# Hybrid recurrent and top-k attention block with squared-ReLU MLP and RMS norms

A Trainium2 kernel in raw Bass, and a series of changes to it. Each change is traced through the code, then its result is given.

The kernel streams weight units through two slots: `sp` loads `raw`, `act` copies it to `whi`, `dve` subtracts to get `wlo`, and `pe` multiplies the split pairs into the PSUM `stream` banks. The counts `raw_in`, `hi_ready`, `lo_ready` and `quarter` order these four steps, and `drained` tells `pe` when a `stream` bank may be written again. Around this stream run the first norm, the indexer with its top-k rounds, the recurrent branch, the attention heads, the output projection into `h` and a squared-ReLU MLP in eight groups. At the end `pool` multiplies most of `h` by `gfin`, the row factor `rs3` is applied, and `sp` stores each token row once its completion count is reached.

## The inputs

The reference program's inputs, by name, type and shape:

~~~text
x: float32 [1, 512, 2048]
norm_mix_g: float32 [1, 2048]
w_in: float32 [1, 2048, 10320]
conv_w: float32 [1, 4, 1024]
conv_b: float32 [1, 1024]
w_rg_r: float32 [1, 16, 64, 64]
b_rg_r: float32 [1, 1024]
w_rg_i: float32 [1, 16, 64, 64]
b_rg_i: float32 [1, 1024]
lru_lambda: float32 [1, 1024]
w_branch_rnn: float32 [1, 1024, 2048]
w_branch_attn: float32 [1, 1024, 2048]
w_out: float32 [1, 2048, 2048]
norm_mlp_g: float32 [1, 2048]
w_mlp_up: float32 [1, 2048, 8192]
w_mlp_down: float32 [1, 8192, 2048]
norm_final_g: float32 [2048]
~~~

## The kernel

This version passes the check below. Parts that the changes do not touch are left out, as marked.

~~~python
import numpy as np
import concourse.bass as bass
from concourse import mybir
F32 = mybir.dt.float32
F32R = mybir.dt.float32r
ACT = mybir.ActivationFunctionType
ALU = mybir.AluOpType
AX = mybir.AxisListType
P = 128
S = 512
D = 2048
RNN = D // 2
HEADS = 8
HD = 128
IDX_HEADS = 16
IDX_DIM = 64
D_FF = 4 * D
TOPK = min(256, S // 4)
LRU_C = 8.0
EPS = 1e-6
TT = S // P
KD = D // P
KR = RNN // P
PAD = 4
RXW = S + PAD
C_RX, C_RG, C_Q, C_K, C_V = 0, RNN, 2 * RNN, 3 * RNN, 4 * RNN
C_IQ = 5 * RNN
C_IK = C_IQ + IDX_HEADS * IDX_DIM
C_GA = C_IK + IDX_DIM + IDX_HEADS
C_GB = C_GA + D
IKW = IDX_DIM + IDX_HEADS
U_IQRX = 1
U_RG = U_IQRX + 16
U_GA = U_RG + 8
U_WR = U_GA + 16
U_HD = U_WR + 8
U_GB = U_HD + 24
U_WO = U_GB + 24
U_ML = U_WO + 16
MLP_GROUPS = 8
UNITS = U_ML + MLP_GROUPS * 16
B_IQRX = 1
B_RG = B_IQRX + 16
B_GA = B_RG + 8
B_WR = B_GA + 16
B_HD = B_WR + 16
B_GB = B_HD + 24
B_WO = B_GB + 32
B_ML = B_WO + 16
NEG = -3.0e38
CHUNK_W = [P * (t + 1) for t in range(TT)]
CHUNK_O = [sum(CHUNK_W[:t]) for t in range(TT)]
PACKED = sum(CHUNK_W)
PR_GMLP, PR_CW, PR_CB, PR_BR, PR_BI, PR_LAM = 0, 16, 48, 56, 64, 72
PR_ROWS = 80
LRU_DVE = ["conv0", "conv1", "conv2", "conv3", "asq", "var", "gated", "u", "scan", "y", "lo"]
LRU_ACT = ["r", "i", "a", "th", "mult", "hi"]
def lru_dve(i, step, j):
    return 2 * len(LRU_DVE) * i + 2 * LRU_DVE.index(step) + j + 1
def lru_act(i, step, j):
    return 2 * len(LRU_ACT) * i + 2 * LRU_ACT.index(step) + j + 1
class Semaphores:
    def __init__(self, nc):
        self.x_in = [nc.alloc_semaphore(f"x_in{t}") for t in range(TT)]
        self.gmix_in = nc.alloc_semaphore("gmix_in")
        self.ik_hi = nc.alloc_semaphore("ik_hi")
        self.ik_lo = nc.alloc_semaphore("ik_lo")
        self.iq_hi = nc.alloc_semaphore("iq_hi")
        self.kq_hi = nc.alloc_semaphore("kq_hi")
        self.fin_g = nc.alloc_semaphore("fin_g")
        self.fin_sum = nc.alloc_semaphore("fin_sum")
        self.par_in = nc.alloc_semaphore("par_in")
        self.g_in = nc.alloc_semaphore("g_in")
        self.ikd_in = nc.alloc_semaphore("ikd_in")
        self.bd_in = nc.alloc_semaphore("bd_in")
        self.h_in = nc.alloc_semaphore("h_in")
        self.out_st = nc.alloc_semaphore("out_st")
        self.ident_ok = nc.alloc_semaphore("ident_ok")
        self.zeros_ok = nc.alloc_semaphore("zeros_ok")
        self.mask_ok = nc.alloc_semaphore("mask_ok")
        self.par_t = nc.alloc_semaphore("par_t")
        self.par_ok = nc.alloc_semaphore("par_ok")
        self.lam_step = nc.alloc_semaphore("lam_step")
        self.x_ready = nc.alloc_semaphore("x_ready")
        self.xs_ready = nc.alloc_semaphore("xs_ready")
        self.ss_ready = nc.alloc_semaphore("ss_ready")
        self.root_table = nc.alloc_semaphore("root_table")
        self.rs_ready = nc.alloc_semaphore("rs_ready")
        self.feat_t = nc.alloc_semaphore("feat_t")
        self.feat_hi = nc.alloc_semaphore("feat_hi")
        self.feat_lo = nc.alloc_semaphore("feat_lo")
        self.hi_ready = nc.alloc_semaphore("hi_ready")
        self.lo_ready = nc.alloc_semaphore("lo_ready")
        self.quarter = nc.alloc_semaphore("quarter")
        self.drained = nc.alloc_semaphore("drained")
        self.iwt = nc.alloc_semaphore("iwt")
        self.iw_ok = nc.alloc_semaphore("iw_ok")
        self.idx_mm = nc.alloc_semaphore("idx_mm")
        self.relu_done = nc.alloc_semaphore("relu_done")
        self.acc_done = nc.alloc_semaphore("acc_done")
        self.topk_step = nc.alloc_semaphore("topk_step")
        self.sel_ok = nc.alloc_semaphore("sel_ok")
        self.lru_mm = nc.alloc_semaphore("lru_mm")
        self.lru_v = nc.alloc_semaphore("lru_v")
        self.lru_a = nc.alloc_semaphore("lru_a")
        self.scores_ready = nc.alloc_semaphore("scores_ready")
        self.biased = nc.alloc_semaphore("biased")
        self.negmax = nc.alloc_semaphore("negmax")
        self.exped = nc.alloc_semaphore("exped")
        self.recip = nc.alloc_semaphore("recip")
        self.normed = nc.alloc_semaphore("normed")
        self.p_t = nc.alloc_semaphore("p_t")
        self.pt_done = nc.alloc_semaphore("pt_done")
        self.v_t = nc.alloc_semaphore("v_t")
        self.vt_ok = nc.alloc_semaphore("vt_ok")
        self.av_ready = nc.alloc_semaphore("av_ready")
        self.yb_done = nc.alloc_semaphore("yb_done")
        self.yb_hi = nc.alloc_semaphore("yb_hi")
        self.yb_lo = nc.alloc_semaphore("yb_lo")
        self.mix_ok = nc.alloc_semaphore("mix_ok")
        self.mix_hi = nc.alloc_semaphore("mix_hi")
        self.mix_lo = nc.alloc_semaphore("mix_lo")
        self.ss2_ok = nc.alloc_semaphore("ss2_ok")
        self.rs2_ok = nc.alloc_semaphore("rs2_ok")
        self.mlp_hi = nc.alloc_semaphore("mlp_hi")
        self.mlp_sq = nc.alloc_semaphore("mlp_sq")
        self.mlp_lo = nc.alloc_semaphore("mlp_lo")
        self.fin_ss = nc.alloc_semaphore("fin_ss")
        self.fin_rs = nc.alloc_semaphore("fin_rs")
        self.fin_ok = nc.alloc_semaphore("fin_ok")
        self.raw_in = [nc.alloc_semaphore(f"raw_in{k}") for k in range(2)]
def hybrid_block(nc, x, g_mix, w_in, conv_w, conv_b, w_r, b_r, w_i, b_i, lam, w_br, w_ba, w_out,
                 g_mlp, w_up, w_down, g_fin, out):
    KB = 1024
    BASE = (nc.sbuf_base + 63) // 64 * 64
    def at(name, kb, shape, dt):
        return nc.alloc_sbuf_tensor_at(name, shape, dt, offset=BASE + int(kb * KB))
    raw = [at(f"raw{s}", 8 * s, [P, 2048], F32) for s in range(2)]
    whi = [at(f"whi{s}", 16 + 8 * s, [P, 2048], F32R) for s in range(2)]
    wlo = [at(f"wlo{s}", 32 + 8 * s, [P, 2048], F32R) for s in range(2)]
# ... lines 141 to 206 left out
    stream = [nc.alloc_psum_tensor(f"stream{b}", [P, S], F32) for b in range(4)]
    aux = [nc.alloc_psum_tensor(f"aux{b}", [P, S], F32) for b in range(4)]
# ... lines 209 to 219 left out
    def chunks(*tensors):
        return [t[:, k, 0:S] for t in tensors for k in range(t.shape[1])]
# ... lines 222 to 227 left out
    def four(t):
        return t[:].rearrange("p (k n) -> p k n", k=4)
    def eight(t):
        return t[:].rearrange("p (k n) -> p k n", k=8)
# ... lines 232 to 234 left out
    def _(sp):
        def load(n, slot, dst, src):
            if not isinstance(n, int) or n >= 2:
                sp.wait_ge(s.lo_ready, n - 1)
            sp.dma_start(dst, src).then_inc(raw_in[slot], 16)
        def blocks(n, cols, src, k0=0, units=4):
            for j in range(units):
                load(n + j, (U_IQRX + j) % 2, four(raw[(U_IQRX + j) % 2]),
                     src[:, k0 + 4 * j:k0 + 4 * j + 4, cols])
        sp.wait_ge(s.x_in[1], 16)
        load(0, 0, raw[0][:, 0:KD * IKW].rearrange("p (k n) -> p k n", k=KD),
             w_in_k[:, :, C_IK:C_IK + IKW])
        sp.wait_ge(s.x_in[TT - 1], 16)
        for i in range(2):
            blocks(U_IQRX + 8 * i, bass.ds(C_IQ + 512 * i, 512), w_in_k)
            blocks(U_IQRX + 8 * i + 4, bass.ds(C_RX + 512 * i, 512), w_in_k)
        with sp.Fori(0, 2) as i:
            blocks(U_RG + 4 * i, bass.ds(C_RG + 512 * i, 512), w_in_k)
        with sp.Fori(0, 4) as i:
# ... lines 254 to 268 left out
                blocks(U_ML + 16 * g + 4 * b, bass.ds(1024 * g + 512 * b, 512), w_up_k)
            for c in range(4):
                for kh in range(2):
                    j = 8 + 2 * c + kh
                    slot = (U_ML + j) % 2
                    load(U_ML + 16 * g + j, slot, four(raw[slot]),
                         w_down_k[:, bass.ds(8 * g + 4 * kh, 4), 512 * c:512 * c + 512])
        for t in range(TT):
            sp.wait_ge(s.fin_ok, 2 * t + 2)
            sp.dma_start(out_t[:, t], h[:, t]).then_inc(s.out_st, 16)
        sp.wait_ge(s.out_st, 16 * TT)
    @block.gpsimd
    def _(pool):
        pool.memset(ident[:], 0.0).then_inc(s.zeros_ok, 1)
        pool.memset(bd[:], 0.0).then_inc(s.zeros_ok, 1)
        pool.memset(eps, EPS).then_inc(s.zeros_ok, 1)
        for hh in range(HEADS):
            pool.memset(slopes[:, hh:hh + 1], 2.0 ** (-8.0 * (hh + 1) / HEADS)).then_inc(s.zeros_ok, 1)
        pool.wait_ge(s.zeros_ok, 3)
        pool.affine_select(out=ident[:], in_=ident[:], compare_op=ALU.not_equal, fill=1.0, base=0,
                           pattern=[[-1, P]], channel_multiplier=1).then_inc(s.ident_ok, 1)
        def load_bd(i):
            for j in range(2):
                for g, w in enumerate((w_r, w_i)):
                    for b in range(2):
                        pool.dma_start(bd[64 * b:64 * b + 64, j, g, 64 * b:64 * b + 64],
                                       w[0, bass.ds(4 * i + 2 * j + b, 1)].rearrange("a d e -> (a d) e")
                                       ).then_inc(s.bd_in, 16)
        load_bd(0)
        pool.wait_ge(s.feat_t, KD)
        pool.wait_ge(s.xs_ready, TT)
        pool.iota(dist[:], [[1, S]], base=0, channel_multiplier=-1,
                  allow_small_or_imprecise_dtypes=True).then_inc(s.mask_ok, 1)
        pool.memset(score[:], 0.0).then_inc(s.mask_ok, 1)
        pool.memset(rx[:, :, 0:PAD], 0.0).then_inc(s.mask_ok, 1)
        pool.wait_ge(s.mask_ok, 3)
        for t in range(1, TT):
            o = CHUNK_O[t] - P
            v = score[:, o:o + CHUNK_W[t]]
            pool.affine_select(out=v, in_=v, compare_op=ALU.is_ge, fill=NEG, base=P * t,
                               pattern=[[-1, CHUNK_W[t]]], channel_multiplier=1).then_inc(s.mask_ok, 1)
        pool.affine_select(out=abias[:, 0:P], in_=dist[:, 0:P], compare_op=ALU.is_ge, fill=NEG, base=0,
                           pattern=[[-1, P]], channel_multiplier=1).then_inc(s.mask_ok, 1)
        with pool.Fori(1, 4) as i:
            pool.wait_ge(s.lru_mm, 2 * i)
            load_bd(i)
        pool.wait_ge(s.quarter, 4 * U_WO)
        pool.wait_ge(s.mix_ok, 16)
        for i in range(4):
            if i:
                pool.wait_ge(s.drained, B_WO + 4 * i)
            pool.dma_start(h[:, :, 512 * i:512 * i + 512], x_t[:, :, 512 * i:512 * i + 512]).then_inc(s.h_in, 16)
        pool.wait_ge(s.ss2_ok, TT)
        pool.dma_start(gfin[:], g_fin.rearrange("(a d) -> a d", a=1).broadcast_to([P, D])).then_inc(s.g_in, 16)
        pool.wait_ge(s.g_in, 16)
        for c in range(3):
            for t in range(TT):
                pool.wait_ge(s.fin_ss, TT * c + t + 1)
                v = h[:, t, 512 * c:512 * c + 512]
                pool.tensor_tensor(v, v, gfin[:, 512 * c:512 * c + 512], ALU.mult).then_inc(s.fin_g, 1)
    @block.scalar
    def _(act):
        for t in range(TT):
            act.dma_start(xt[:, t], x_t[:, t]).then_inc(s.x_in[t], 16)
            if t == 0:
                act.dma_start(gmix[:], g_mix.broadcast_to([P, D])).then_inc(s.gmix_in, 16)
# ... lines 335 to 339 left out
        def hi(n, slot, landed, width=2048):
            act.wait_ge(raw_in[slot], 16 * landed)
            if not isinstance(n, int) or n >= 2:
                act.wait_ge(s.quarter, 4 * n - 4)
            nc.scalar.copy(whi[slot][:, 0:width], raw[slot][:, 0:width]).then_inc(s.hi_ready, 1)
        def next_hi(base, per, i, j):
            b = base + j + 1
            hi(b + per * i, b % 2, b // 2 + 1 + (per // 2) * i)
        act.wait_ge(s.zeros_ok, 3)
        nc.scalar.activation(small[:, 96:97], eps, ACT.Sqrt).then_inc(s.root_table, 1)
        def u_hi_part(t):
            for k in range(4):
                act.wait_ge(s.feat_t, 4 * t + k + 1)
                nc.scalar.copy(uhi[:, 4 * k:4 * k + 4, P * t:P * t + P],
                               aux[k][:].rearrange("p (c n) -> p c n", c=4)).then_inc(s.feat_hi, 1)
        for t in range(TT):
            act.wait_ge(s.x_in[t], 16)
            if t:
                act.wait_ge(s.ss_ready, t)
            nc.scalar.activation(junk1[:], xt[:, t], ACT.Square, accum_out=ss1[:, t:t + 1]).then_inc(s.ss_ready, 1)
            act.wait_ge(s.ss_ready, t + 1)
            nc.scalar.activation(ss1[:, t:t + 1], ss1[:, t:t + 1], ACT.Sqrt, bias=eps, scale=1.0 / D).then_inc(s.rs_ready, 1)
            if t:
                u_hi_part(t - 1)
# ... lines 364 to 367 left out
        act.wait_ge(s.lam_step, 2)
        nc.scalar.activation(sp_t[:, 1], sp_t[:, 0], ACT.Exp, scale=-1.0).then_inc(s.lam_step, 1)
        hi(1, 1, 1)
        act.wait_ge(s.quarter, 4)
        act.wait_ge(s.feat_lo, KD)
        nc.scalar.copy(ikw[0:IKW, :], stream[0][0:IKW, :]).then_inc(s.drained, 1)
        act.wait_ge(s.drained, 1)
        act.dma_start(ikd[IDX_DIM:2 * IDX_DIM, :], ikw[0:IDX_DIM, :]).then_inc(s.ikd_in, 16)
        nc.scalar.copy(ikhi[0:IDX_DIM, :], ikw[0:IDX_DIM, :]).then_inc(s.ik_hi, 1)
        act.wait_ge(s.iwt, 1)
        nc.scalar.activation(iwq[:], aux[0][:, 0:(TT - 1) * IKW].rearrange("p (t c) -> p t c", t=TT - 1)[:, :, IDX_DIM:IKW],
                             ACT.Copy, scale=IDX_DIM ** -0.5 * IDX_HEADS ** -0.5).then_inc(s.iw_ok, 1)
        act.wait_ge(s.ikd_in, 16)
        nc.scalar.copy(ikhi[IDX_DIM:P, :], ikd[IDX_DIM:P, :]).then_inc(s.ik_hi, 1)
        act.sem_inc(s.relu_done, 4)
        def relu_step(i, st):
            t = 1 + st % 3
            for hh in range(2):
                b = 2 * (st % 2) + hh
                act.wait_ge(s.acc_done, 24 * i + 2 * st + hh + 1)
                act.wait_ge(s.idx_mm, 24 * i + 2 * st + hh + 1)
                nc.scalar.activation(rbuf[:, b, 0:CHUNK_W[t]], aux[b][:, 0:CHUNK_W[t]], ACT.Relu).then_inc(s.relu_done, 1)
        with act.Fori(0, 2) as i:
            for j in range(8):
                next_hi(U_IQRX, 8, i, j)
                for q in range(4):
                    if j == 3:
                        act.wait_ge(s.quarter, 4 * (U_IQRX + 3) + q + 1 + 32 * i)
                        nc.scalar.copy(iqhi[:, q], stream[q][:]).then_inc(s.iq_hi, 1)
                    if j == 7:
                        act.wait_ge(s.quarter, 4 * (U_IQRX + 7) + q + 1 + 32 * i)
                        nc.scalar.copy(rx[:, bass.ds(4 * i + q, 1), PAD:RXW].rearrange("p a n -> p (a n)"), stream[q][:]).then_inc(s.drained, 1)
                    if j >= 4 and q < 3:
                        relu_step(i, 3 * (j - 4) + q)
# ... lines 402 to 436 left out
        def exp_of(H, j):
            act.wait_ge(s.negmax, 4 * H + 4)
            for t in range(TT):
                o = CHUNK_O[t]
                v = sm[:, j, o:o + CHUNK_W[t]]
                nc.scalar.activation(v, v, ACT.Exp, bias=smneg[:, 4 * j + t:4 * j + t + 1],
                                     accum_out=smsum[:, 4 * j + t:4 * j + t + 1]).then_inc(s.exped, 1)
        def pt_copy(H, banks=(2, 3, 4)):
            for b, (o, n) in enumerate(((0, 512), (512, 512), (1024, 256))):
                act.wait_ge(s.p_t, H + 1)
                nc.scalar.copy(pt[:, o:o + n], bank[banks[b]][:, 0:n]).then_inc(s.pt_done, 1)
        def vt_copy(p):
            for j in range(2):
                act.wait_ge(s.v_t, p + 1)
                nc.scalar.copy(vt[:, j], bank[5 + j][:].rearrange("p (t d) -> p t d", t=TT)).then_inc(s.vt_ok, 1)
        def yb_copy(p, j):
            act.wait_ge(s.av_ready, 2 * p + j + 1)
            dst = yb[:, 2 * p + j] if isinstance(p, int) else yb[:, bass.ds(2 * p + j, 1)].rearrange("p a n -> p (a n)")
            nc.scalar.copy(dst, bank[5 + j][:]).then_inc(s.yb_done, 1)
        def head_hi(p, j, dst, scale):
            for m in range(2):
                act.wait_ge(s.quarter, 4 * (U_HD + j) + 2 * m + 2 + 24 * p)
                nc.scalar.activation(dst[:, m], stream[m][:], ACT.Copy, scale=scale).then_inc(s.kq_hi, 1)
# ... lines 460 to 513 left out
        def v_hi_part(c0):
            for c in range(c0, c0 + 4):
                act.wait_ge(s.feat_t, KD + c + 1)
                nc.scalar.activation(v_hi[c], aux[c % 4][:], ACT.Copy,
                                     scale=par[:, PR_GMLP + c:PR_GMLP + c + 1]).then_inc(s.feat_hi, 1)
        with act.Fori(0, 3) as i:
            for j in range(4):
# ... lines 521 to 526 left out
        next_hi(U_WO, 4, 3, 3)
        act.wait_ge(s.quarter, 4 * U_ML)
        v_hi_part(8)
        def mlp(g, first, last):
            for b in range(2):
                for j in range(4):
                    next_hi(U_ML, 16, g, 4 * b + j)
                    if first and b == 0 and j == 0:
                        v_hi_part(12)
                    if first and b == 0 and j == 1:
                        for t in range(TT):
                            if t:
                                act.wait_ge(s.ss2_ok, t)
                            act.wait_ge(s.drained, B_ML)
                            nc.scalar.activation(junk2[:], h[:, t], ACT.Square,
                                                 accum_out=ss2[:, t:t + 1]).then_inc(s.ss2_ok, 1)
                for q in range(4):
                    act.wait_ge(s.quarter, 4 * (U_ML + 4 * b + 3) + q + 1 + 64 * g)
                    nc.scalar.activation(relu_h[:, q], stream[q][:], ACT.Relu).then_inc(s.drained, 1)
                for q in range(4):
                    act.wait_ge(s.mlp_sq, 8 * g + 4 * b + q + 1)
                    nc.scalar.copy(hidhi[:, 4 * b + q], sq_h[:, q]).then_inc(s.mlp_hi, 1)
            for c in range(4):
                for kh in range(2):
                    j = 8 + 2 * c + kh
                    if not (last and j == 15):
                        next_hi(U_ML, 16, g, j)
                if last:
                    for t in range(TT):
                        act.wait_ge(s.drained, B_ML + 24 * g + 8 + 4 * c + t + 1)
                        if c or t:
                            act.wait_ge(s.fin_ss, 4 * c + t)
                        nc.scalar.activation(finjunk[:], h[:, t, 512 * c:512 * c + 512], ACT.Square,
                                             accum_out=sq3[:, t, c:c + 1]).then_inc(s.fin_ss, 1)
                        if c == 3:
                            act.wait_ge(s.fin_sum, t + 1)
                            nc.scalar.activation(ss3[:, t:t + 1], ss3[:, t:t + 1], ACT.Sqrt, bias=eps,
                                                 scale=1.0 / D).then_inc(s.fin_rs, 1)
        mlp(0, True, False)
        with act.Fori(1, MLP_GROUPS - 1) as g:
            mlp(g, False, False)
        mlp(MLP_GROUPS - 1, False, True)
    @block.vector
    def _(dve):
        V = nc.vector
        def lo(n, slot, width=2048):
            dve.wait_ge(s.hi_ready, n + 1)
            V.tensor_tensor(wlo[slot][:, 0:width], raw[slot][:, 0:width], whi[slot][:, 0:width].bitcast(F32),
                            ALU.subtract).then_inc(s.lo_ready, 1)
        def next_lo(base, per, i, j):
            b = base + j + 1
            lo(b + per * i, b % 2)
        def u_lo_part(t):
            for k in range(4):
                dve.wait_ge(s.feat_hi, 4 * t + k + 1)
                part = ulo[:, 4 * k:4 * k + 4, P * t:P * t + P]
                V.tensor_tensor(part, aux[k][:].rearrange("p (c n) -> p c n", c=4),
                                uhi[:, 4 * k:4 * k + 4, P * t:P * t + P].bitcast(F32),
                                ALU.subtract).then_inc(s.feat_lo, 1)
        for t in range(TT):
            dve.wait_ge(s.rs_ready, t + 1)
            V.reciprocal(rs1[:, t:t + 1], ss1[:, t:t + 1]).then_inc(s.x_ready, 1)
            dve.wait_ge(s.x_ready, t + 1)
            dve.wait_ge(s.gmix_in, 16)
            V.scalar_tensor_tensor(out=xt[:, t], in0=xt[:, t], scalar=rs1[:, t:t + 1], in1=gmix[:],
# ... lines 592 to 599 left out
        def lam_op(ins):
            n_lam[0] += 1
            ins.then_inc(s.lam_step, 1)
            dve.wait_ge(s.lam_step, n_lam[0])
# ... lines 604 to 640 left out
        with dve.Fori(0, 2) as i:
            for j in range(8):
                next_lo(U_IQRX, 8, i, j)
                if j == 3:
                    for q in range(4):
                        dve.wait_ge(s.iq_hi, 4 * i + q + 1)
                        V.tensor_tensor(iqlo[:, q], stream[q][:], iqhi[:, q].bitcast(F32),
                                        ALU.subtract).then_inc(s.drained, 1)
                if j >= 4:
                    for q in range(3):
                        acc_step(i, 3 * (j - 4) + q)
        step = [0]
        def tk(ins):
            step[0] += 1
            ins.then_inc(s.topk_step, 1)
        dve.wait_ge(s.acc_done, 52)
        tk(V.tensor_copy(work[:], score[:]))
        for r in range(TOPK // 8):
            for t in range(1, TT):
                o, n = CHUNK_O[t] - P, CHUNK_W[t]
                dve.wait_ge(s.topk_step, step[0])
                tk(V.max(top8, work[:, o:o + n]))
                dve.wait_ge(s.topk_step, step[0])
                tk(V.match_replace(work[:, o:o + n], top8, work[:, o:o + n], NEG))
            if r % 2 == 1:
                n = U_RG + r // 2 + 1
                lo(n, n % 2)
        for t in range(1, TT):
            o, n = CHUNK_O[t] - P, CHUNK_W[t]
            dve.wait_ge(s.topk_step, step[0])
            tk(V.tensor_tensor(work[:, o:o + n], score[:, o:o + n], work[:, o:o + n], ALU.is_gt))
            dve.wait_ge(s.topk_step, step[0])
            tk(V.tensor_scalar(work[:, o:o + n], work[:, o:o + n], -1.0, -NEG, ALU.add, ALU.mult))
            dve.wait_ge(s.topk_step, step[0])
            V.scalar_tensor_tensor(out=abias[:, o + P:o + P + n], in0=dist[:, 0:n], scalar=-float(P * t),
                                   in1=work[:, o:o + n], op0=ALU.add, op1=ALU.add).then_inc(s.sel_ok, 1)
        xc, rr, ii, aa, th = (lru[n] for n in ("xc", "rr", "ii", "aa", "th"))
        def one(t, i, j, a=0, b=S):
            return t[:, bass.ds(2 * i + j, 1), a:b].rearrange("p a n -> p (a n)")
        with dve.Fori(0, 4) as i:
# ... lines 681 to 711 left out
            for j in range(2):
                dve.wait_ge(s.lru_a, lru_act(i, "hi", j))
                V.tensor_tensor(one(yalo, i, j), xc[:, j], one(yahi, i, j).bitcast(F32), ALU.subtract).then_inc(s.lru_v, 1)
            dve.wait_ge(s.lru_v, lru_dve(i, "lo", 1))
            next_lo(U_GA, 4, i, 3)
        with dve.Fori(0, 4) as i:
            next_lo(U_WR, 2, i, 0)
            next_lo(U_WR, 2, i, 1)
            for q in range(4):
                m = mix[:, bass.ds(4 * i + q, 1)].rearrange("p a n -> p (a n)")
                dve.wait_ge(s.quarter, 4 * (U_WR + 1) + q + 1 + 8 * i)
                V.tensor_tensor(m, stream[q][:], m, ALU.mult).then_inc(s.drained, 1)
        place = [(3, 384), (4, 0), (3, 0), (2, 0)]
# ... lines 725 to 737 left out
        def quotient(H, j):
            dve.wait_ge(s.exped, 4 * H + 4)
            V.reciprocal(sminv[:, 4 * j:4 * j + 4], smsum[:, 4 * j:4 * j + 4]).then_inc(s.recip, 1)
            dve.wait_ge(s.recip, H + 1)
            for t in range(TT):
                o, n = CHUNK_O[t], CHUNK_W[t]
                V.tensor_scalar(sm[:, j, o:o + n], sm[:, j, o:o + n], sminv[:, 4 * j + t:4 * j + t + 1], None,
                                ALU.mult).then_inc(s.normed, 1)
        def kq_lo(p, first, hi_t, lo_t, scale):
            for m in range(2):
                dve.wait_ge(s.kq_hi, first + m + 1 + 4 * p)
                V.scalar_tensor_tensor(out=lo_t[:, m], in0=stream[m][:], scalar=scale,
                                       in1=hi_t[:, m].bitcast(F32), op0=ALU.mult,
                                       op1=ALU.subtract).then_inc(s.drained, 1)
        with dve.Fori(0, 4) as p:
            next_lo(U_HD, 6, p, 0)
# ... lines 754 to 764 left out
            for m in range(2):
                dve.wait_ge(s.quarter, 4 * (U_HD + 5) + 2 * m + 2 + 24 * p)
                V.tensor_copy(vf[:, m], stream[m][:]).then_inc(s.drained, 1)
        def gate_b(i, first, last):
            for j in range(3):
# ... lines 770 to 782 left out
            for q in range(4):
                m = mix[:, 4 * i + q] if isinstance(i, int) else \
                    mix[:, bass.ds(4 * i + q, 1)].rearrange("p a n -> p (a n)")
                if q >= 2:
                    dve.wait_ge(s.mix_ok, 4 * i + q - 1)
                dve.wait_ge(s.quarter, 4 * (U_GB + 5) + q + 1 + 24 * i)
                V.tensor_tensor(ga_tmp[:, q % 2], stream[q][:], gb[:, q], ALU.mult).then_inc(s.drained, 1)
                dve.wait_ge(s.drained, B_GB + 4 + q + 1 + 8 * i)
                V.tensor_tensor(m, m, ga_tmp[:, q % 2], ALU.add).then_inc(s.mix_ok, 1)
        gate_b(0, True, False)
# ... lines 793 to 795 left out
        for c in range(KD - 4, KD):
            dve.wait_ge(s.mix_hi, c + 1)
            V.tensor_tensor(mlo[:, c], mix[:, c], mhi[:, c].bitcast(F32), ALU.subtract).then_inc(s.mix_lo, 1)
        def v_lo_part(c0):
            for c in range(c0, c0 + 4):
                dve.wait_ge(s.feat_hi, KD + c + 1)
                V.scalar_tensor_tensor(out=v_lo[c], in0=aux[c % 4][:], scalar=par[:, PR_GMLP + c:PR_GMLP + c + 1],
                                       in1=v_hi[c].bitcast(F32), op0=ALU.mult, op1=ALU.subtract).then_inc(s.feat_lo, 1)
        def out_sums(i):
            dve.wait_ge(s.h_in, 16 * i + 16)
            for t in range(TT):
                v = h[:, t, bass.ds(512 * i, 512)]
                dve.wait_ge(s.quarter, 4 * (U_WO + 3) + t + 1 + 16 * i)
                V.tensor_tensor(v, stream[t][:], v, ALU.add).then_inc(s.drained, 1)
        with dve.Fori(0, 3) as i:
            for j in range(4):
                next_lo(U_WO, 4, i, j)
            out_sums(i)
        next_lo(U_WO, 4, 3, 0)
        v_lo_part(0)
        next_lo(U_WO, 4, 3, 1)
        v_lo_part(4)
        next_lo(U_WO, 4, 3, 2)
        next_lo(U_WO, 4, 3, 3)
        out_sums(3)
        v_lo_part(8)
        def mlp(g, first, last):
            for b in range(2):
                for j in range(4):
                    next_lo(U_ML, 16, g, 4 * b + j)
                    if first and b == 0 and j == 0:
                        v_lo_part(12)
                for q in range(4):
                    dve.wait_ge(s.drained, B_ML + 4 * b + q + 1 + 24 * g)
                    V.tensor_tensor(sq_h[:, q], relu_h[:, q], relu_h[:, q], ALU.mult).then_inc(s.mlp_sq, 1)
                for q in range(4):
                    dve.wait_ge(s.mlp_hi, 8 * g + 4 * b + q + 1)
                    V.tensor_tensor(hidlo[:, 4 * b + q], sq_h[:, q], hidhi[:, 4 * b + q].bitcast(F32),
                                    ALU.subtract).then_inc(s.mlp_lo, 1)
            if first:
                dve.wait_ge(s.ss2_ok, TT)
                V.tensor_scalar(ss2, ss2, 1.0 / D, EPS, ALU.mult, ALU.add).then_inc(s.rs2_ok, 1)
                dve.wait_ge(s.rs2_ok, 1)
                V.reciprocal(rs2, ss2).then_inc(s.rs2_ok, 1)
                dve.wait_ge(s.rs2_ok, 2)
            for c in range(4):
                for kh in range(2):
                    j = 8 + 2 * c + kh
                    if not (last and j == 15):
                        next_lo(U_ML, 16, g, j)
                for t in range(TT):
                    v = h[:, t, 512 * c:512 * c + 512]
                    dve.wait_ge(s.quarter, 4 * (U_ML + 9 + 2 * c) + t + 1 + 64 * g)
                    V.scalar_tensor_tensor(out=v, in0=stream[t][:], scalar=rs2[:, t:t + 1], in1=v,
                                           op0=ALU.mult, op1=ALU.add).then_inc(s.drained, 1)
                    if last and c == 3:
                        last_norm(t)
        def last_norm(t):
            dve.wait_ge(s.fin_ss, 12 + t + 1)
            V.tensor_reduce(ss3[:, t:t + 1], sq3[:, t], AX.X, ALU.add).then_inc(s.fin_sum, 1)
            dve.wait_ge(s.fin_rs, t + 1)
            V.reciprocal(rs3[:, t:t + 1], ss3[:, t:t + 1]).then_inc(s.x_ready, 1)
            dve.wait_ge(s.x_ready, TT + t + 1)
            dve.wait_ge(s.g_in, 16)
            V.scalar_tensor_tensor(out=h[:, t, 1536:D], in0=h[:, t, 1536:D], scalar=rs3[:, t:t + 1],
                                   in1=gfin[:, 1536:D], op0=ALU.mult, op1=ALU.mult).then_inc(s.fin_ok, 1)
            dve.wait_ge(s.fin_g, 8 + t + 1)
            V.tensor_scalar(h[:, t, 0:1536], h[:, t, 0:1536], rs3[:, t:t + 1], None,
                            ALU.mult).then_inc(s.fin_ok, 1)
        mlp(0, True, False)
        with dve.Fori(1, MLP_GROUPS - 1) as g:
            mlp(g, False, False)
        mlp(MLP_GROUPS - 1, False, True)
    @block.tensor
    def _(pe):
        T = nc.tensor
        PE_ONLY = [pe.engine]
        def loop(a, b):
            return nc.Fori(a, b, engines=PE_ONLY, hint_back_edge=True)
        def products(dst, pairs, first, last):
            n = len(pairs)
            for k, (ah, al, bh, bl) in enumerate(pairs):
                T.matmul(dst, ah, bh, start=first and k == 0, stop=False)
                T.matmul(dst, ah, bl, start=False, stop=False)
                ins = T.matmul(dst, al, bh, start=False, stop=last and k == n - 1)
            return ins
        def all_four(d):
            return [d - 4 + m + 1 for m in range(4)]
        def feature_unit(n, slot, hi_t, lo_t, k0, first, last, free):
            pe.wait_ge(s.lo_ready, n + 1)
            wh, wl = four(whi[slot]), four(wlo[slot])
            for m in range(4):
                if first and free is not None:
                    pe.wait_ge(s.drained, free[m])
                c = slice(P * m, P * m + P)
                products(stream[m][:], [(wh[:, k, c], wl[:, k, c], hi_t[k0 + k], lo_t[k0 + k])
                                        for k in range(4)], first, last).then_inc(s.quarter, 1)
                yield m
        def token_unit(n, slot, hi_t, lo_t, k0, first, last, free):
            pe.wait_ge(s.lo_ready, n + 1)
            wh, wl = four(whi[slot]), four(wlo[slot])
            for t in range(TT):
                if first:
                    pe.wait_ge(s.drained, free + t + 1)
                c = slice(P * t, P * t + P)
                products(stream[t][:], [(hi_t[k0 + k][:, c], lo_t[k0 + k][:, c], wh[:, k], wl[:, k])
                                        for k in range(4)], first, last).then_inc(s.quarter, 1)
        def feature_block(base, i, per, off, units, hi_t, lo_t, free, after=()):
            for j in range(units):
                for _ in feature_unit(base + off + j + per * i, (base + off + j) % 2, hi_t, lo_t, 4 * j,
                                      j == 0, j == units - 1, free):
                    pass
                if j < len(after):
                    after[j]()
        def turn_h(c0):
            for c in range(c0, c0 + 4):
                pe.wait_ge(s.feat_lo, KD + max(c - 3, 0))
                for t in range(TT):
                    ins = T.transpose(aux[c % 4][:, P * t:P * t + P], h[:, t, P * c:P * c + P], ident[:])
                ins.then_inc(s.feat_t, 1)
        pe.wait_ge(s.ident_ok, 1)
        for t in range(TT):
            pe.wait_ge(s.xs_ready, t + 1)
            for k in range(4):
                if t:
                    pe.wait_ge(s.feat_lo, 4 * (t - 1) + k + 1)
                for c in range(4 * k, 4 * k + 4):
                    ins = T.transpose(aux[k][:, P * (c % 4):P * (c % 4) + P], xt[:, t, P * c:P * c + P], ident[:])
                ins.then_inc(s.feat_t, 1)
        pe.wait_ge(s.par_in, 16 * 6)
        T.transpose(bank[3][:, 0:PR_ROWS], par_rows[:], ident[0:PR_ROWS, 0:PR_ROWS]).then_inc(s.par_t, 1)
        pe.wait_ge(s.lo_ready, 1)
        pe.wait_ge(s.feat_lo, KD)
        wh = whi[0][:, 0:KD * IKW].rearrange("p (k n) -> p k n", k=KD)
        wl = wlo[0][:, 0:KD * IKW].rearrange("p (k n) -> p k n", k=KD)
        for q in range(4):
            products(stream[0][0:IKW, :], [(wh[:, k], wl[:, k], u_hi[k], u_lo[k]) for k in range(4 * q, 4 * q + 4)],
                     q == 0, q == 3).then_inc(s.quarter, 1)
        pe.wait_ge(s.drained, 1)
        for t in range(1, TT):
            ins = T.transpose(aux[0][:, IKW * (t - 1):IKW * t], ikw[0:IKW, P * t:P * t + P], ident[0:IKW, 0:IKW])
        ins.then_inc(s.iwt, 1)
        def idx_step(i, st):
            j, t = st // 3, 1 + st % 3
            for hh in range(2):
                b = 2 * (st % 2) + hh
                r = slice(IDX_DIM * hh, IDX_DIM * hh + IDX_DIM)
                pe.wait_ge(s.relu_done, 24 * i + 2 * st + hh + 1)
                c, n = slice(P * t, P * t + P), CHUNK_W[t]
                products(aux[b][:, 0:n], [(iqhi[r, j, c], iqlo[r, j, c], ikhi[r, 0:n], iklo[r, 0:n])],
                         True, True).then_inc(s.idx_mm, 1)
        with loop(0, 2) as i:
            n = U_IQRX + 8 * i
            pe.wait_ge(s.drained, B_IQRX + 8 * i)
            feature_block(U_IQRX, i, 8, 0, 4, u_hi, u_lo, None)
            pe.wait_ge(s.ik_lo, 2)
            pe.wait_ge(s.iw_ok, 1)
            for j in range(4, 8):
                for q in feature_unit(n + j, (U_IQRX + j) % 2, u_hi, u_lo, 4 * (j - 4), j == 4, j == 7,
                                      all_four(B_IQRX + 4 + 8 * i)):
                    if q < 3:
                        if j == 4 and q == 0:
                            pe.wait_ge(s.drained, B_IQRX + 4 + 8 * i)
                        idx_step(i, 3 * (j - 4) + q)
        with loop(0, 2) as i:
            feature_block(U_RG, i, 4, 0, 4, u_hi, u_lo, all_four(B_RG + 4 * i))
        with loop(0, 4) as i:
            def lru_gates():
                pe.wait_ge(s.bd_in, 128 * i + 128)
                for j in range(2):
                    pe.wait_ge(s.lru_v, lru_dve(i, "conv3", j))
                    T.matmul(aux[2 * j][:], bd[:, j, 0], lru["xc"][:, j], start=True, stop=True)
                    T.matmul(aux[2 * j + 1][:], bd[:, j, 1], lru["xc"][:, j], start=True,
                             stop=True).then_inc(s.lru_mm, 1)
            feature_block(U_GA, i, 4, 0, 4, u_hi, u_lo, all_four(B_GA + 4 * i), [lru_gates])
        pe.wait_ge(s.lru_v, lru_dve(1, "lo", 1))
        with loop(0, 4) as i:
            feature_block(U_WR, i, 2, 0, 2, ya_hi, ya_lo, all_four(B_WR + 4 * i),
                          [lambda: pe.wait_ge(s.lru_v, lru_dve(3, "lo", 1))])
        def pair_unit(n, slot, half, free):
            pe.wait_ge(s.lo_ready, n + 1)
            wh, wl = eight(whi[slot]), eight(wlo[slot])
            for m in range(2):
                if half == 0:
                    pe.wait_ge(s.drained, free + m + 1)
                c = slice(P * m, P * m + P)
                for k0 in (0, 4):
                    products(stream[m][:], [(wh[:, k, c], wl[:, k, c], u_hi[8 * half + k], u_lo[8 * half + k])
                                            for k in range(k0, k0 + 4)],
                             half == 0 and k0 == 0, half == 1 and k0 == 4).then_inc(s.quarter, 1)
        place = [(3, 384), (4, 0), (3, 0), (2, 0)]
        def head_scores(p):
            pe.wait_ge(s.drained, B_HD + 4 + 6 * p)
            for j in range(2):
                for t in (3, 2, 0, 1):
                    b, c = place[t]
                    n = CHUNK_W[t]
                    qs = slice(P * t, P * t + P)
                    ins = products(bank[b + 3 * j][:, c:c + n],
                                   [(qhi[:, j, qs], qlo[:, j, qs], khi[:, j, 0:n], klo[:, j, 0:n])], True, True)
                ins.then_inc(s.scores_ready, 1)
        def turn_v(p):
            pe.wait_ge(s.drained, B_HD + 6 + 6 * p)
            for j in range(2):
                for t in range(TT):
                    ins = T.transpose(bank[5 + j][:, P * t:P * t + P], vf[:, j, P * t:P * t + P], ident[:])
            ins.then_inc(s.v_t, 1)
# ... lines 1003 to 1016 left out
        def values(H, j, vt_count):
            pe.wait_ge(s.pt_done, 3 * H + 3)
            pe.wait_ge(s.vt_ok, vt_count)
            for kc in range(TT):
                o = [0, 512, 1024, 896][kc]
                n = S - P * kc
                ins = T.matmul(bank[5 + j][:, P * kc:S], vt[:, j, kc], pt[:, o:o + n], start=kc == 0, stop=kc == 3)
            ins.then_inc(s.av_ready, 1)
# ... lines 1025 to 1049 left out
            def after0():
                turn_v(3)
                turn_p(6, 0, (4, 7, 6))
            def after1():
                values(6, 0, 8)
                turn_p(7, 1, (4, 7, 5))
            def after2():
                values(7, 1, 8)
# ... lines 1058 to 1065 left out
        def project(i, after):
            for j in range(4):
                pe.wait_ge(s.mix_lo, 4 * j + 4)
                token_unit(U_WO + 4 * i + j, (U_WO + j) % 2, m_hi, m_lo, 4 * j, j == 0, j == 3, B_WO - 4 + 4 * i)
                if j < len(after):
                    after[j]()
# ... lines 1072 to 1074 left out
        def mlp(g, first):
            d = B_ML + 24 * g
            def after0():
                pe.wait_ge(s.drained, B_ML)
                turn_h(12)
            def after1():
                pe.wait_ge(s.feat_lo, KD + 12)
            def after2():
                pe.wait_ge(s.feat_lo, 2 * KD)
            for b in range(2):
                feature_block(U_ML, g, 16, 4 * b, 4, v_hi, v_lo, all_four(d + 4 * b),
                              [after0, after1, after2] if first and b == 0 else ())
            for c in range(4):
                for kh in range(2):
                    j = 8 + 2 * c + kh
                    pe.wait_ge(s.mlp_lo, 8 * g + 4 * kh + 4)
                    token_unit(U_ML + 16 * g + j, (U_ML + j) % 2, hid_hi, hid_lo, 4 * kh, kh == 0, kh == 1,
                               d + 4 + 4 * c)
# ... lines 1093 to 1097 left out
INPUTS = ["x", "norm_mix_g", "w_in", "conv_w", "conv_b", "w_rg_r", "b_rg_r", "w_rg_i", "b_rg_i", "lru_lambda",
          "w_branch_rnn", "w_branch_attn", "w_out", "norm_mlp_g", "w_mlp_up", "w_mlp_down", "norm_final_g"]
def kernel(**inputs):
# ... lines 1101 to 1104 left out
    for name in INPUTS:
        a = np.ascontiguousarray(inputs[name])
        arrays[f"in_{name}"] = a
        args.append(nc.dram_tensor(f"in_{name}", a.shape, F32, kind="ExternalInput").ap())
    args.append(nc.dram_tensor("out", (1, S, D), F32, kind="ExternalOutput").ap())
# ... lines 1110 to 1112 left out
~~~

## The check

Each version is built for the chip and then run in the instruction-level simulator with its race detector on. The run must end, and the outputs must be finite and agree with the reference within bounds. A version can fail by a data race (a PSUM bank conflict among them), a semaphore race, a deadlock, NaN or inf, wrong values, a read of memory that it has not written, or a refusal by the build. The simulator fills memory that was never written with NaN and refuses most reads of bytes that still belong to an earlier tile.

## Change 1, to the kernel above

~~~diff
--- before.py
+++ after.py
@@ -84,7 +84,6 @@
         self.x_ready = nc.alloc_semaphore("x_ready")
         self.xs_ready = nc.alloc_semaphore("xs_ready")
         self.ss_ready = nc.alloc_semaphore("ss_ready")
-        self.root_table = nc.alloc_semaphore("root_table")
         self.rs_ready = nc.alloc_semaphore("rs_ready")
         self.feat_t = nc.alloc_semaphore("feat_t")
         self.feat_hi = nc.alloc_semaphore("feat_hi")
@@ -314,10 +313,7 @@
             load_bd(i)
         pool.wait_ge(s.quarter, 4 * U_WO)
         pool.wait_ge(s.mix_ok, 16)
-        for i in range(4):
-            if i:
-                pool.wait_ge(s.drained, B_WO + 4 * i)
-            pool.dma_start(h[:, :, 512 * i:512 * i + 512], x_t[:, :, 512 * i:512 * i + 512]).then_inc(s.h_in, 16)
+        pool.dma_start(h[:], x_t).then_inc(s.h_in, 16)
         pool.wait_ge(s.ss2_ok, TT)
         pool.dma_start(gfin[:], g_fin.rearrange("(a d) -> a d", a=1).broadcast_to([P, D])).then_inc(s.g_in, 16)
         pool.wait_ge(s.g_in, 16)
@@ -346,7 +342,6 @@
             b = base + j + 1
             hi(b + per * i, b % 2, b // 2 + 1 + (per // 2) * i)
         act.wait_ge(s.zeros_ok, 3)
-        nc.scalar.activation(small[:, 96:97], eps, ACT.Sqrt).then_inc(s.root_table, 1)
         def u_hi_part(t):
             for k in range(4):
                 act.wait_ge(s.feat_t, 4 * t + k + 1)
@@ -656,15 +651,15 @@
         dve.wait_ge(s.acc_done, 52)
         tk(V.tensor_copy(work[:], score[:]))
         for r in range(TOPK // 8):
+            if r % 2 == 0:
+                n = U_RG + r // 2 + 1
+                lo(n, n % 2)
             for t in range(1, TT):
                 o, n = CHUNK_O[t] - P, CHUNK_W[t]
                 dve.wait_ge(s.topk_step, step[0])
                 tk(V.max(top8, work[:, o:o + n]))
                 dve.wait_ge(s.topk_step, step[0])
                 tk(V.match_replace(work[:, o:o + n], top8, work[:, o:o + n], NEG))
-            if r % 2 == 1:
-                n = U_RG + r // 2 + 1
-                lo(n, n % 2)
         for t in range(1, TT):
             o, n = CHUNK_O[t] - P, CHUNK_W[t]
             dve.wait_ge(s.topk_step, step[0])
@@ -802,11 +797,11 @@
                 V.scalar_tensor_tensor(out=v_lo[c], in0=aux[c % 4][:], scalar=par[:, PR_GMLP + c:PR_GMLP + c + 1],
                                        in1=v_hi[c].bitcast(F32), op0=ALU.mult, op1=ALU.subtract).then_inc(s.feat_lo, 1)
         def out_sums(i):
-            dve.wait_ge(s.h_in, 16 * i + 16)
             for t in range(TT):
                 v = h[:, t, bass.ds(512 * i, 512)]
                 dve.wait_ge(s.quarter, 4 * (U_WO + 3) + t + 1 + 16 * i)
                 V.tensor_tensor(v, stream[t][:], v, ALU.add).then_inc(s.drained, 1)
+        dve.wait_ge(s.h_in, 16)
         with dve.Fori(0, 3) as i:
             for j in range(4):
                 next_lo(U_WO, 4, i, j)
~~~

The change removes the early `ACT.Sqrt` activation with `root_table`, loads `h` in one transfer that `dve` awaits once, and moves each top-k `lo` from the end of an odd round to the start of the even round before it. Two things are to be checked: whether all of `h` is free when that transfer starts, and whether each moved `lo` gets its `hi_ready` count without later `dve` work.

`pool` starts the transfer after `quarter` reaches `4 * U_WO`, 388, when all products of units 0 to 96 are done, and after `mix_ok` 16. The first of the former loads wrote `h[:, :, 0:512]` in all four token rows on these same counts. The dropped gates on `drained` counted adds of `out_sums(i - 1)`, which touch the column block before block `i`, so they ordered no access to block `i` itself. The one transfer brings `h_in` to 16, and `dve` awaits 16 ahead of every `out_sums`. That wait now also stands ahead of the `lo` of unit 98, but the transfer needs only the products through unit 96 and `mix_ok` 16, for which `dve` has done its part by then.

`TOPK` is 128, so 16 rounds hold eight calls, `n` from 18 to 25, in unchanged order. The rounds that a call overtakes add to `topk_step`, which `dve` itself awaits; they supply nothing to `hi`. `hi(n)` needs its load and `quarter` at `4 * n - 4`, the products of units through `n - 2`. Load and products alike need `lo_ready` at `n - 1`, which `lo(n - 2)` gave earlier on `dve`. The same `quarter` count frees `wlo[n % 2]`, so each call gets `hi_ready` and a free slot.

Verdict: it passes the check.

Result: the version passed the check.

## Change 2, to the kernel above

~~~diff
--- before.py
+++ after.py
@@ -128,6 +128,7 @@
         self.fin_ss = nc.alloc_semaphore("fin_ss")
         self.fin_rs = nc.alloc_semaphore("fin_rs")
         self.fin_ok = nc.alloc_semaphore("fin_ok")
+        self.fin_half = nc.alloc_semaphore("fin_half")
         self.raw_in = [nc.alloc_semaphore(f"raw_in{k}") for k in range(2)]
 def hybrid_block(nc, x, g_mix, w_in, conv_w, conv_b, w_r, b_r, w_i, b_i, lam, w_br, w_ba, w_out,
                  g_mlp, w_up, w_down, g_fin, out):
@@ -275,6 +276,7 @@
                          w_down_k[:, bass.ds(8 * g + 4 * kh, 4), 512 * c:512 * c + 512])
         for t in range(TT):
             sp.wait_ge(s.fin_ok, 2 * t + 2)
+            sp.wait_ge(s.fin_half, t + 1)
             sp.dma_start(out_t[:, t], h[:, t]).then_inc(s.out_st, 16)
         sp.wait_ge(s.out_st, 16 * TT)
     @block.gpsimd
@@ -562,6 +564,10 @@
                             act.wait_ge(s.fin_sum, t + 1)
                             nc.scalar.activation(ss3[:, t:t + 1], ss3[:, t:t + 1], ACT.Sqrt, bias=eps,
                                                  scale=1.0 / D).then_inc(s.fin_rs, 1)
+                            act.wait_ge(s.fin_g, 8 + t + 1)
+                            act.wait_ge(s.x_ready, TT + t + 1)
+                            nc.scalar.activation(h[:, t, 0:1024], h[:, t, 0:1024], ACT.Copy,
+                                                 scale=rs3[:, t:t + 1]).then_inc(s.fin_half, 1)
         mlp(0, True, False)
         with act.Fori(1, MLP_GROUPS - 1) as g:
             mlp(g, False, False)
@@ -860,7 +866,7 @@
             V.scalar_tensor_tensor(out=h[:, t, 1536:D], in0=h[:, t, 1536:D], scalar=rs3[:, t:t + 1],
                                    in1=gfin[:, 1536:D], op0=ALU.mult, op1=ALU.mult).then_inc(s.fin_ok, 1)
             dve.wait_ge(s.fin_g, 8 + t + 1)
-            V.tensor_scalar(h[:, t, 0:1536], h[:, t, 0:1536], rs3[:, t:t + 1], None,
+            V.tensor_scalar(h[:, t, 1024:1536], h[:, t, 1024:1536], rs3[:, t:t + 1], None,
                             ALU.mult).then_inc(s.fin_ok, 1)
         mlp(0, True, False)
         with dve.Fori(1, MLP_GROUPS - 1) as g:
~~~

The change moves the final `rs3` scaling of `h[:, t, 0:1024]` from the vector engine to the scalar engine, signalled by a new semaphore `fin_half`. Two things are to be checked: whether the waits on `fin_g` and `x_ready` order the new activation after the writers of its operands and can always be met, and whether the store of `h[:, t]` waits for both engines' scaling.

`fin_g` counts the `pool` products by column block, then by row: row `t` gets counts `t + 1`, `t + 5` and `t + 9`. The activation waits for `8 + t + 1`. By the Trainium skill (GPSIMD Engine Reference) each core finishes its share of an instruction before it starts the next, so both products on columns 0:1024 are complete. `x_ready` holds 4 from the first norm, and the reciprocal that writes `rs3[:, t:t + 1]` brings it to `TT + t + 1`. Both counts can be met: `pool` needs `fin_ss` up to 12, given by `act` when `c` was 2, and the reciprocal needs `fin_rs` at `t + 1`, given by the `ACT.Sqrt` just before. `last_norm` runs on counts that the new activation does not supply.

For row `t`, `dve` writes columns 1536:2048 and 1024:1536 and adds two to `fin_ok`. `act` writes 0:1024 and adds one to `fin_half`. The three ranges are disjoint and cover the row. `sp` awaits `fin_ok` at `2 * t + 2` and `fin_half` at `t + 1` before `sp.dma_start(out_t[:, t], h[:, t])`, so the store follows both engines.

Verdict: it passes the check.

Result: the version passed the check.

## Change 3, to the kernel above

~~~diff
--- before.py
+++ after.py
@@ -314,10 +314,7 @@
             load_bd(i)
         pool.wait_ge(s.quarter, 4 * U_WO)
         pool.wait_ge(s.mix_ok, 16)
-        for i in range(4):
-            if i:
-                pool.wait_ge(s.drained, B_WO + 4 * i)
-            pool.dma_start(h[:, :, 512 * i:512 * i + 512], x_t[:, :, 512 * i:512 * i + 512]).then_inc(s.h_in, 16)
+        pool.dma_start(h[:], x_t).then_inc(s.h_in, 16)
         pool.wait_ge(s.ss2_ok, TT)
         pool.dma_start(gfin[:], g_fin.rearrange("(a d) -> a d", a=1).broadcast_to([P, D])).then_inc(s.g_in, 16)
         pool.wait_ge(s.g_in, 16)
~~~

The change replaces the four column-wise loads of `h`, three of them gated on `drained`, with one transfer of the whole buffer that increments `h_in` once by 16. Two things are to be checked: whether all of `h` is free of other uses when the transfer starts, and whether `h_in` reaches every count that `out_sums` waits for.

The transfer starts after `quarter` 388, the products of units 0 to 96, and `mix_ok` 16. The gates it drops counted adds by `out_sums(i - 1)` into other columns of `h`, and the first add stands behind `h_in` 16. That place holds.

`sp`-side loads do not touch `h_in`; the transfer on `pool` adds 16 to it, once. `out_sums(0)` waits for 16 and passes, bringing `drained` from 113 to 117. In the next trip `dve.wait_ge(s.h_in, 16 * i + 16)` asks for 32, while `h_in` stands at 16.

`dve` therefore never makes the adds that take `drained` past 117. `pe` finishes `project` block 1 and, at unit 105, the first of block 2, waits for `B_WO - 4 + 8 + 1`, which is 118. `act` stops in `hi(107)`, which needs `quarter` at 424, the products of unit 105. `pool` has moved on to `pool.wait_ge(s.ss2_ok, TT)`, and `act` gives those counts only after `drained` reaches `B_ML`, 129. `pe`, `act` and `pool` wait behind `dve`, and `dve` waits for a count that nothing left will raise: a deadlock.

Verdict: it deadlocks.

Result: the version deadlocked.

~~~text
DeadlockException: Deadlock detected!
simulate(): machine quiescent with 30 timeline(s) still parked — deadlock:
  core 0 I-1826: parked on SemWait { wait: SyncWait { sync_type: semaphore, id: 133, ant_name: Some("quarter"), wait_mode: sem_ge_reg, wait_value: None, wait_reg: Some("Activation_tmp_1823") }, receive_overhead_ns: 8 }
  core 0 I-3719: parked on SemWait { wait: SyncWait { sync_type: semaphore, id: 115, ant_name: Some("h_in"), wait_mode: sem_ge_reg, wait_value: None, wait_reg: Some("DVE_tmp_3715") }, receive_overhead_ns: 11 }
  core 0 I-664: parked on SemWait { wait: SyncWait { sync_type: semaphore, id: 162, ant_name: Some("ss2_ok"), wait_mode: sem_ge_imm, wait_value: Some(4), wait_reg: None }, receive_overhead_ns: 8 }
[cut]
~~~

## Change 4, on top of change 2

~~~diff
--- before.py
+++ after.py
@@ -931,12 +931,15 @@
         pe.wait_ge(s.par_in, 16 * 6)
         T.transpose(bank[3][:, 0:PR_ROWS], par_rows[:], ident[0:PR_ROWS, 0:PR_ROWS]).then_inc(s.par_t, 1)
         pe.wait_ge(s.lo_ready, 1)
-        pe.wait_ge(s.feat_lo, KD)
         wh = whi[0][:, 0:KD * IKW].rearrange("p (k n) -> p k n", k=KD)
         wl = wlo[0][:, 0:KD * IKW].rearrange("p (k n) -> p k n", k=KD)
-        for q in range(4):
-            products(stream[0][0:IKW, :], [(wh[:, k], wl[:, k], u_hi[k], u_lo[k]) for k in range(4 * q, 4 * q + 4)],
-                     q == 0, q == 3).then_inc(s.quarter, 1)
+        for half in range(2):
+            pe.wait_ge(s.feat_lo, 8 * half + 8)
+            c = slice(256 * half, 256 * half + 256)
+            for q in range(2):
+                products(stream[0][0:IKW, c], [(wh[:, k], wl[:, k], u_hi[k][:, c], u_lo[k][:, c])
+                                               for k in range(8 * q, 8 * q + 8)],
+                         q == 0, q == 1).then_inc(s.quarter, 1)
         pe.wait_ge(s.drained, 1)
         for t in range(1, TT):
             ins = T.transpose(aux[0][:, IKW * (t - 1):IKW * t], ikw[0:IKW, P * t:P * t + P], ident[0:IKW, 0:IKW])
~~~

The change splits the product that fills `stream[0][0:IKW, :]` into two 256-column halves, each with its own `feat_lo` wait and accumulation group. Two things are to be checked: whether `feat_lo` at `8 * half + 8` covers every column of `u_hi` and `u_lo` that the half reads, and whether the second half's start flag leaves the first half's finished sums intact.

`u_lo_part(t)` adds one to `feat_lo` for each of four chunk groups, after writing columns `P * t` to `P * t + P` of that group. Count 8 therefore means rows `t` 0 and 1 of all 16 chunks, which are columns 0:256, and count 16 means columns 256:512. The halves read exactly these ranges. Each subtraction first waits for `feat_hi` at `4 * t + k + 1`, so the matching columns of `uhi` are written too. Each half covers chunks 0 to 7, then 8 to 15.

`stream[0]` is 512 fp32 columns, one 2 KiB bank. Half 1 starts with a `start=True` matmul in that bank. The Trainium skill (PSUM — Partial Sum Buffer) states that such a matmul clears `has_written` bits over the bank, not data. Half 0 has by then issued its last matmul and adds nothing more, so its sums stay. Half 1's later matmuls find the bits of their own columns set and accumulate. Two halves of two steps add four to `quarter`, the count that `act.wait_ge(s.quarter, 4)` needs before it copies the bank.

Verdict: it passes the check.

Result: the version passed the check.

## Change 5, on top of change 4

~~~diff
--- before.py
+++ after.py
@@ -668,9 +668,6 @@
                 tk(V.max(top8, work[:, o:o + n]))
                 dve.wait_ge(s.topk_step, step[0])
                 tk(V.match_replace(work[:, o:o + n], top8, work[:, o:o + n], NEG))
-            if r % 2 == 1:
-                n = U_RG + r // 2 + 1
-                lo(n, n % 2)
         for t in range(1, TT):
             o, n = CHUNK_O[t] - P, CHUNK_W[t]
             dve.wait_ge(s.topk_step, step[0])
@@ -808,7 +805,6 @@
                 V.scalar_tensor_tensor(out=v_lo[c], in0=aux[c % 4][:], scalar=par[:, PR_GMLP + c:PR_GMLP + c + 1],
                                        in1=v_hi[c].bitcast(F32), op0=ALU.mult, op1=ALU.subtract).then_inc(s.feat_lo, 1)
         def out_sums(i):
-            dve.wait_ge(s.h_in, 16 * i + 16)
             for t in range(TT):
                 v = h[:, t, bass.ds(512 * i, 512)]
                 dve.wait_ge(s.quarter, 4 * (U_WO + 3) + t + 1 + 16 * i)
~~~

The change deletes the `lo` calls made during the top-k rounds and the `h_in` wait at the head of `out_sums`. Two things are to be checked: whether `wlo` is still written and `lo_ready` still counted for the units from `U_RG + 1` through `U_GA`, and whether `out_sums` reads each part of `h` only after its load has landed.

`next_lo(U_IQRX, 8, i, j)` ends with unit 17, so `lo_ready` stands at 18, one count per unit from 0. `TOPK` is 128, and the deleted calls served units 18 to 25 over 16 rounds. `feature_unit` for unit 18 waits for `lo_ready` at 19. Without it `quarter` stops at 72, the products of units 0 to 17.

`hi(n)` needs `quarter` at `4 * n - 4`; unit 20 would need 76, so `hi_ready` can reach 20 and no more. `sp` is held too: `load` of unit 20 waits for `lo_ready` 19. After top-k, `dve` comes to the recurrent loop, where every `next_lo` on `U_GA` names unit 26 or later and so asks for `hi_ready` 27 or more; the call closing trip 0 asks for 30. `dve` waits on `act`, `act` needs both the load from `sp` and the products from `pe`, and these two wait on `dve`: a deadlock.

`out_sums` is a second fault. Its `quarter` wait orders it after `pe`, and nothing then orders its read of `h` after the `pool` load that signals `h_in`. Those adds belong to units from 97 on, which are never reached.

Verdict: it deadlocks.

Result: the version deadlocked.

~~~text
DeadlockException: Deadlock detected!
simulate(): machine quiescent with 41 timeline(s) still parked — deadlock:
  core 0 I-3046: parked on SemWait { wait: SyncWait { sync_type: semaphore, id: 131, ant_name: Some("hi_ready"), wait_mode: sem_ge_reg, wait_value: None, wait_reg: Some("DVE_tmp_3043") }, receive_overhead_ns: 7 }
  core 0 I-5085: parked on DeviceAcquire { device: Engine { engine: PE, component: WAIT_STAGE }, role: OTHER, parts: DeviceParts { mask: 65535, mode: 0 } }
  core 0 I-5085: parked on SemWait { wait: SyncWait { sync_type: semaphore, id: 132, ant_name: Some("lo_ready"), wait_mode: sem_ge_reg, wait_value: None, wait_reg: Some("PE_tmp_5082") }, receive_overhead_ns: 29 }
  core 0 I-5086: parked on DeviceAcquire { device: Engine { engine: PE, component: WAIT_STAGE }, role: OTHER, parts: DeviceParts { mask: 65535, mode: 0 } }
[cut]
~~~

## Change 6, on top of change 1

~~~diff
--- before.py
+++ after.py
@@ -127,6 +127,7 @@
         self.fin_ss = nc.alloc_semaphore("fin_ss")
         self.fin_rs = nc.alloc_semaphore("fin_rs")
         self.fin_ok = nc.alloc_semaphore("fin_ok")
+        self.fin_half = nc.alloc_semaphore("fin_half")
         self.raw_in = [nc.alloc_semaphore(f"raw_in{k}") for k in range(2)]
 def hybrid_block(nc, x, g_mix, w_in, conv_w, conv_b, w_r, b_r, w_i, b_i, lam, w_br, w_ba, w_out,
                  g_mlp, w_up, w_down, g_fin, out):
@@ -240,7 +241,6 @@
             for j in range(units):
                 load(n + j, (U_IQRX + j) % 2, four(raw[(U_IQRX + j) % 2]),
                      src[:, k0 + 4 * j:k0 + 4 * j + 4, cols])
-        sp.wait_ge(s.x_in[1], 16)
         load(0, 0, raw[0][:, 0:KD * IKW].rearrange("p (k n) -> p k n", k=KD),
              w_in_k[:, :, C_IK:C_IK + IKW])
         sp.wait_ge(s.x_in[TT - 1], 16)
@@ -855,7 +855,7 @@
             V.scalar_tensor_tensor(out=h[:, t, 1536:D], in0=h[:, t, 1536:D], scalar=rs3[:, t:t + 1],
                                    in1=gfin[:, 1536:D], op0=ALU.mult, op1=ALU.mult).then_inc(s.fin_ok, 1)
             dve.wait_ge(s.fin_g, 8 + t + 1)
-            V.tensor_scalar(h[:, t, 0:1536], h[:, t, 0:1536], rs3[:, t:t + 1], None,
+            V.tensor_scalar(h[:, t, 1024:1536], h[:, t, 1024:1536], rs3[:, t:t + 1], None,
                             ALU.mult).then_inc(s.fin_ok, 1)
         mlp(0, True, False)
         with dve.Fori(1, MLP_GROUPS - 1) as g:
@@ -920,12 +920,15 @@
         pe.wait_ge(s.par_in, 16 * 6)
         T.transpose(bank[3][:, 0:PR_ROWS], par_rows[:], ident[0:PR_ROWS, 0:PR_ROWS]).then_inc(s.par_t, 1)
         pe.wait_ge(s.lo_ready, 1)
-        pe.wait_ge(s.feat_lo, KD)
         wh = whi[0][:, 0:KD * IKW].rearrange("p (k n) -> p k n", k=KD)
         wl = wlo[0][:, 0:KD * IKW].rearrange("p (k n) -> p k n", k=KD)
-        for q in range(4):
-            products(stream[0][0:IKW, :], [(wh[:, k], wl[:, k], u_hi[k], u_lo[k]) for k in range(4 * q, 4 * q + 4)],
-                     q == 0, q == 3).then_inc(s.quarter, 1)
+        for half in range(2):
+            pe.wait_ge(s.feat_lo, 8 * half + 8)
+            c = slice(256 * half, 256 * half + 256)
+            for q in range(2):
+                products(stream[0][0:IKW, c], [(wh[:, k], wl[:, k], u_hi[k][:, c], u_lo[k][:, c])
+                                               for k in range(8 * q, 8 * q + 8)],
+                         q == 0, q == 1).then_inc(s.quarter, 1)
         pe.wait_ge(s.drained, 1)
         for t in range(1, TT):
             ins = T.transpose(aux[0][:, IKW * (t - 1):IKW * t], ikw[0:IKW, P * t:P * t + P], ident[0:IKW, 0:IKW])
~~~

The change allocates `fin_half`, drops the `x_in[1]` wait before the first weight load, narrows the last `tensor_scalar` to columns 1024 to 1536, and splits the `stream[0][0:IKW, :]` product into two column halves. Two things are to be checked: whether each half's `feat_lo` wait covers the `u_hi` and `u_lo` columns it reads, and whether every column of `h[:, t]` is scaled by `rs3` before its store.

`u_lo_part(t)` gives four `feat_lo` counts for each block of 128 columns, each after its `feat_hi` wait. Count 8 covers columns 0:256 of all 16 chunks of `uhi` and `ulo`, and count 16 covers 256:512, so each half reads finished data. Half 1's `start=True` clears status bits and not the finished sums, and the four steps still bring `quarter` to 4. This place holds.

In `last_norm(t)` the `scalar_tensor_tensor` multiplies `h[:, t, 1536:D]` by `rs3[:, t:t + 1]` and by `gfin`. The narrowed `tensor_scalar` multiplies columns 1024:1536 by `rs3`. Columns 0:1024 were part of that instruction in the version it starts from; now they carry only the `gfin` product from `pool`. `fin_half` is allocated, but the diff puts no scaling behind it.

Both `dve` instructions still add to `fin_ok`, so `sp` passes `2 * t + 2` and stores the row. The wait on `fin_g` at `8 + t + 1` keeps the store behind the `pool` products, so it is ordered. Half of each stored row lacks the factor of the final norm, and the values are wrong.

Verdict: it gives wrong values.

Result: the version gave wrong values.

~~~text
output 0 (1, 512, 2048): relative error 7.953e+00 (under 2e-2 is asked for); farthest at (0, 116, 309): -526.7062377929688 for -41.17546463012695
~~~
